# A change to a kernel

A Trainium2 kernel in raw Bass. Each change is traced through the code before it is run; then its result is given, and at the end why.

## The inputs

From the reference program:

~~~python
D_MODEL = 1024
BATCH = 1
SEQ = 512
DEPTH = 1
DEC_BATCH = 1
DEC_SEQ = 1024
PAST_LEN = 128
GRID_W = 64
N_Q_HEADS = 8
N_KV_HEADS = 2
GQA_GROUP = N_Q_HEADS // N_KV_HEADS
HEAD_DIM = 64
ATTN_WIDTH = N_Q_HEADS * HEAD_DIM
KV_WIDTH = N_KV_HEADS * HEAD_DIM
ROPE_THETA = 10000.0
Q_BLOCK = 128
M_HEADS = 4
M_HEAD_DIM = 128
M_WIDTH = M_HEADS * M_HEAD_DIM
M_CHUNK = 64
N_GATE_PRE = 4 * M_HEADS
D_FF = 2816
CONV_W = 3
EPS = 1e-6
IN_SIZES = (ATTN_WIDTH, KV_WIDTH, KV_WIDTH,
            M_WIDTH, M_WIDTH, M_WIDTH, M_WIDTH,
            N_GATE_PRE,
            D_MODEL, D_MODEL)
D_IN = ATTN_WIDTH + 2 * KV_WIDTH + 4 * M_WIDTH + N_GATE_PRE + 2 * D_MODEL
kernel_name = "hybrid_axial_gqa_mlstm_convffn_encoder"
_drawn_inputs = setup_inputs
def setup_inputs(seed: int = 0) -> dict:
    key = jax.random.key(seed)
    ks = jax.random.split(key, 24)
    f32 = jnp.float32
    def w(k, shape, fan_in):
        return jax.random.normal(k, shape, f32) * (fan_in ** -0.5)
    def gain(k, shape):
        return 1.0 + 0.05 * jax.random.normal(k, shape, f32)
    kb = jax.random.split(ks[17], 4)
    fbias = jnp.linspace(3.0, 6.0, M_HEADS, dtype=f32)
    b_if = jnp.concatenate([
        0.1 * jax.random.normal(kb[0], (M_HEADS,), f32),
        fbias + 0.1 * jax.random.normal(kb[1], (M_HEADS,), f32),
        0.1 * jax.random.normal(kb[2], (M_HEADS,), f32),
        fbias + 0.1 * jax.random.normal(kb[3], (M_HEADS,), f32)])
    b_if = jnp.tile(b_if[None], (DEPTH, 1))
    return {
        "x_prompt": jax.random.normal(ks[0], (BATCH, SEQ, D_MODEL), f32),
        "x_sample": jax.random.normal(ks[1], (DEC_BATCH, DEC_SEQ, D_MODEL), f32),
        "norm_mix_pre": gain(ks[2], (DEPTH, D_MODEL)),
        "w_in": w(ks[3], (DEPTH, D_MODEL, D_IN), D_MODEL),
        "b_if": b_if,
        "q_norm": gain(ks[4], (DEPTH, HEAD_DIM)),
        "k_norm": gain(ks[5], (DEPTH, HEAD_DIM)),
        "mlstm_norm": gain(ks[6], (DEPTH, M_WIDTH)),
        "w_attn_o": w(ks[7], (DEPTH, ATTN_WIDTH, D_MODEL), ATTN_WIDTH),
        "w_mlstm_o": w(ks[8], (DEPTH, M_WIDTH, D_MODEL), M_WIDTH),
        "w_out": w(ks[9], (DEPTH, D_MODEL, D_MODEL), D_MODEL),
        "norm_mix_post": gain(ks[10], (DEPTH, D_MODEL)),
        "norm_ffn_pre": gain(ks[11], (DEPTH, D_MODEL)),
        "w_up": w(ks[12], (DEPTH, D_MODEL, 2 * D_FF), D_MODEL),
        "conv_w": w(ks[13], (DEPTH, CONV_W, D_FF), CONV_W),
        "conv_b": 0.01 * jax.random.normal(ks[14], (DEPTH, D_FF), f32),
        "w_down": w(ks[15], (DEPTH, D_FF, D_MODEL), D_FF),
        "norm_ffn_post": gain(ks[16], (DEPTH, D_MODEL)),
    }
def setup_inputs(seed=0):
    import zlib
    import numpy as np
    out = dict(_drawn_inputs(seed))
    spreads = {}
    factors = {'q_norm': 8.0, 'k_norm': 8.0, 'conv_b': 8.0, 'mlstm_norm': 2.683}
    for name, (base, spread) in spreads.items():
        noise = np.random.default_rng([zlib.crc32(name.encode()), seed]).standard_normal(out[name].shape)
        drawn = base * np.exp(spread * noise) if base else spread * noise
        out[name] = __import__('jax').numpy.asarray(drawn.astype(out[name].dtype))
    for name, factor in factors.items():
        out[name] = (out[name] * factor).astype(out[name].dtype)
    return out
~~~

## The kernel

This version passes the check below. Parts that the changes do not touch are left out, as marked.

~~~python
from contextlib import ExitStack
import concourse.bass as bass
from concourse import mybir
F32 = mybir.dt.float32
F32R = mybir.dt.float32r
ACT = mybir.ActivationFunctionType
ALU = mybir.AluOpType
AX_X = mybir.AxisListType.X
P = 128
D = 1024
KD = D // P
SEG_TILES = (4, 8)
NT = sum(SEG_TILES)
TOK = NT * P
CH = 512
NCH = TOK // CH
# ... lines 17 to 22 left out
MH, MD = 4, 128
MW = MH * MD
# ... lines 25 to 31 left out
N_GATE = 4 * MH
COL_GA = COL_GATE + N_GATE
Q_SCALE = HEAD ** -0.5
NEG = -1.0e30
SEG_OF_CHUNK = [(0, 4), (4, 12), (4, 12)]
A_GROUPS = 4
def ring(i, c):
    return 2 * i + c, c % 2, i + c // 2
def mm3(pe, out, w_hi, w_lo, x_hi, x_lo, first, last, **kw):
    pe.matmul(out, w_hi, x_hi, start=first, stop=False, **kw)
    pe.matmul(out, w_lo, x_hi, start=False, stop=False, **kw)
    return pe.matmul(out, w_hi, x_lo, start=False, stop=last, **kw)
def norm_and_qkv(nc, k):
    with ExitStack() as ctx:
        def sb(name, shape, dt=F32):
            return ctx.enter_context(nc.sbuf_tensor(name, shape, dt))
        used = []
        def sem(name):
            used.append(ctx.enter_context(nc.semaphore(name)))
            return used[-1]
        fill = k.fill
        WQ = QKV + N_GATE
        wq_hi = sb("wqkv_hi", [P, KD, WQ], F32R)
        wq_lo = sb("wqkv_lo", [P, KD, WQ], F32R)
        raw = sb("wqkv_raw", [P, 4, WQ])
        gain = sb("mix_gain", [P, D])
        qk_gain = sb("qk_gain", [P, NHEADS_QK, HEAD])
        head_gain = sb("head_gain", [P, 2, HEAD])
        cos = sb("cos", [P, NT, HEAD // 2])
# ... lines 61 to 68 stand in the diff
        qk_n = sb("qk_n", [P, NHEADS_QK, HEAD])
        rot_a = sb("rot_a", [P, NHEADS_QK, HEAD // 2])
        rot_b = sb("rot_b", [P, NHEADS_QK, HEAD // 2])
        qk_r = sb("qk_r", [P, NHEADS_QK, HEAD])
        qkT_hi, qkT_lo = (sb(f"qkT_{s}", [P, 2, QK // P, P], F32R) for s in ("hi", "lo"))
        stat = sb("stat", [P, 8])
        qstat = sb("qstat", [P, 4, NHEADS_QK])
        pT2 = ctx.enter_context(nc.psum_tensor("pT", [P, 2, CH], F32))
        pT = pT2[:, :, :].rearrange("p b (a t) -> p (b a) t", t=P)
        fill.pZ = pT2
        pQ = ctx.enter_context(nc.psum_tensor("pQ", [P, 2, D], F32))
        pR = ctx.enter_context(nc.psum_tensor("pR", [P, KD, P], F32))
        gain_in, const_in = sem("mix_gain_in"), sem("const_in")
        w_in = [sem(f"qkv_w_in{b}") for b in range(4)]
        w_hi_done, w_split = sem("qkv_w_hi_done"), sem("qkv_w_split")
        x_in = [sem(f"x_in{b}") for b in range(2)]
        squared, rooted, rs_ready = sem("squared"), sem("rooted"), sem("rs_ready")
        x_scaled, x_turned = sem("x_scaled_s"), sem("x_turned")
        h_hi_done, h_lo_done = sem("h_hi_done"), sem("h_lo_done")
        h_out, v_out, qkT_out = ([sem(f"{n}{b}") for b in range(2)] for n in ("h_out", "v_out", "qkT_out"))
        qkv_done, qk_squared, qk_summed = sem("qkv_done"), sem("qk_squared"), sem("qk_summed")
        qk_rooted, qk_rs, qk_normed = sem("qk_rooted"), sem("qk_rs"), sem("qk_normed")
        v_copied, v_split, gates_placed = sem("v_copied"), sem("v_split_a"), sem("gates_placed")
        qk_gained, half_a, qk_rot = sem("qk_gained"), sem("half_a"), sem("qk_rot")
        qk_turned, qkT_copied, qkT_split = sem("qk_turned"), sem("qkT_copied"), sem("qkT_split")
        gates_kept, gates_zero = sem("gates_kept"), sem("gates_zero")
# ... lines 95 to 97 left out
        tile_of_h = [x.rearrange("(a p) t -> p a t", p=P) for x in (k.h_hi, k.h_lo)]
# ... lines 99 to 101 left out
        def h_tile(t):
            if t < CH // P:
                return fill.h_hi[:, 0:KD, cols(t)], fill.h_lo[:, 0:KD, cols(t)]
            return h_hi[t % 2][:, :, :], h_lo[t % 2][:, :, :]
# ... lines 106 to 164 left out
        def _(act):
# ... lines 166 to 181 left out
            def qk_stats(t):
# ... lines 183 to 195 left out
                act.activation(g_pad[:, b, :].rearrange("p (a d n) -> p d a n", a=2, d=2)[:, :, :, 0:MH],
# ... lines 197 to 210 left out
            act.dma_start(gain[:, :], k.norm_mix_pre.partition_broadcast(P)).then_inc(gain_in, 16)
# ... lines 212 to 241 left out
        def _(dve):
# ... lines 243 to 246 left out
            def scale(t):
# ... lines 248 to 253 left out
                dve.scalar_tensor_tensor(out=xs[:, b, :], in0=x_t[:, b, :], scalar=stat[:, 4 + b:5 + b],
                                         in1=gain[:, :], op0=ALU.mult, op1=ALU.mult).then_inc(x_scaled, 1)
# ... lines 256 to 259 left out
            def qk_norm(t):
# ... lines 261 to 272 left out
                dve.tensor_tensor(qk_n[:, :, :], pQ[:, b, 0:QK].rearrange("p (h d) -> p h d", d=HEAD),
                                  qstat[:, 2, :].unsqueeze(2).to_broadcast([P, NHEADS_QK, HEAD]),
                                  ALU.mult).then_inc(qk_normed, 1)
                dve.wait_ge(qk_normed, t + 1)
                dve.tensor_tensor(qk_n[:, :, :], qk_n[:, :, :], qk_gain[:, :, :], ALU.mult).then_inc(qk_gained, 1)
# ... lines 278 to 283 left out
            dve.wait_ge(gain_in, 16)
# ... lines 285 to 296 left out
            for h0, h1, g, factor in ((0, NQ, 0, Q_SCALE), (NQ, NHEADS_QK, 1, 1.0)):
                dve.tensor_scalar(qk_gain[:, h0:h1, :], head_gain[:, g:g + 1, :].to_broadcast([P, h1 - h0, HEAD]),
                                  factor, None, ALU.mult).then_inc(gain_scaled, 1)
# ... lines 300 to 316 left out
        def _(pool):
            pool.wait_ge(const_in, 64)
            for t in range(NT):
# ... lines 320 to 326 left out
                pool.tensor_tensor(rot_a[:, :, :], x0, c_row, ALU.mult).then_inc(half_a, 1)
                pool.tensor_tensor(rot_b[:, :, :], x1, s_row, ALU.mult).then_inc(half_a, 1)
# ... lines 329 to 334 left out
                pool.tensor_tensor(rot_a[:, :, :], x0, s_row, ALU.mult).then_inc(half_a, 1)
                pool.tensor_tensor(rot_b[:, :, :], x1, c_row, ALU.mult).then_inc(rot_free, 1)
# ... lines 337 to 366 left out
                pe.wait_ge(qk_rot, 2 * t + 2)
                pe.wait_ge(gates_placed, t + 1)
                if t:
                    pe.wait_ge(qkT_split, t)
                    pe.wait_ge(gates_kept, t)
                for a in range(QK // P):
                    pe.transpose(pR[:, a, :], qk_r[:, 2 * a:2 * a + 2, :].rearrange("p h d -> p (h d)"),
                                 k.ident[:, :])
                pe.transpose(pR[:, QK // P, :], g_pad[:, t % 2, :], k.ident[:, :]).then_inc(qk_turned, 1)
            turn_x(0)
            turn_x(1)
            project(0)
            for t in range(NT):
                if t + 2 < NT:
                    turn_x(t + 2)
                if t == NT - 1:
                    fill.run(pe, KD)
                    turn_qk(t - 1)
                else:
                    project(t + 1, t - 1 if t else None)
            fill.run(pe, KD)
            turn_qk(NT - 1)
            fill.run(pe, KD * A_GROUPS - fill.begun)
    return used
def units_by_slot(n, slots, front=0):
    out = [(i + 1) * (n - front) // slots - i * (n - front) // slots for i in range(slots)]
# ... lines 393 to 399 stand in the diff
        def sem(name):
            return ctx.enter_context(nc.semaphore(name))
        self.k, self.slots, self.pZ, self.begun, self.asked = k, self.SLOTS, None, 0, self.KEPT
# ... lines 403 to 415 stand in the diff
            out.append(list(range(done // KD, (done + n) // KD)))
            done += n
        return out
    def place(self, g):
        cc, i = divmod(g, self.PASS)
        return cc, cc // NCH * self.PASS + i
    def frees(self, j):
        cc, kt = divmod(j - self.slots, KD)
        return KD * ((cc + 1) * self.PASS - 1) + kt
    def load_w(self, sp, g):
        if g >= self.groups:
            return
        _, tile = self.place(g)
        col = COL_GA + (tile - 4 * MH) * P if tile >= 4 * MH else COL_M + tile * P
        if g >= 2:
            sp.wait_ge(self.split, g - 1)
        sp.dma_start(self.raw[:, g % 2], self.k.w_in.rearrange("(t p) n -> p t n", p=P)[:, :, col:col + P])\
          .then_inc(self.w_in[g % 2], 16)
    def load_h(self, sp, j):
        cc, kt = divmod(j, KD)
        c, s = cc % NCH, j % self.slots
        if j >= self.slots:
            c0, kt0 = divmod(j - self.slots, KD)
            if kt0 == KD - 1:
# ... lines 440 to 447 stand in the diff
            self.asked += 1
    def store(self, sp, g):
        cc, tile = self.place(g)
        c = cc % NCH
        sp.wait_ge(self.kept, g + 1)
        sp.dma_start(self.k.zT[tile * P:(tile + 1) * P, c * CH:(c + 1) * CH], self.z_st[:, g % self.OUT, :])\
          .then_inc(self.z_out[g % self.OUT], 16)
    def wait_stores(self, sp, groups):
        for b in range(self.OUT):
            sp.wait_ge(self.z_out[b], 16 * len(range(b, groups, self.OUT)))
    def high(self, act, g):
        if g >= self.groups:
            return
        act.wait_ge(self.w_in[g % 2], 16 * (g // 2 + 1))
        if g >= 2:
            act.wait_ge(self.product, g - 1)
        act.activation(self.w_hi[:, g % 2], self.raw[:, g % 2], ACT.Copy).then_inc(self.hi_done, 1)
    def low(self, dve, g):
        if g >= self.groups:
            return
        dve.wait_ge(self.hi_done, g + 1)
        dve.tensor_tensor(self.w_lo[:, g % 2], self.raw[:, g % 2], self.w_hi[:, g % 2].bitcast(F32),
                          ALU.subtract).then_inc(self.split, 1)
    def keep(self, act, g):
        act.wait_ge(self.product, g + 1)
        if g >= self.OUT:
            act.wait_ge(self.z_out[g % self.OUT], 16 * (g // self.OUT))
        act.activation(self.z_st[:, g % self.OUT, :], self.pZ[:, g % 2, :], ACT.Copy).then_inc(self.kept, 1)
    def unit(self, pe, x):
        g, kt = divmod(x, KD)
        cc, i = divmod(g, self.PASS)
        b, j = g % 2, KD * cc + kt
        s = j % self.slots
        if kt == 0:
            pe.wait_ge(self.split, g + 1)
            if g >= 2:
                pe.wait_ge(self.kept, g - 1)
# ... lines 485 to 491 stand in the diff
            done.then_inc(self.h_free, 1)
    def run(self, pe, n):
        for x in range(self.begun, self.begun + n):
            self.unit(pe, x)
        self.begun += n
def attention(nc, k):
    with ExitStack() as ctx:
        def sb(name, shape, dt=F32):
            return ctx.enter_context(nc.sbuf_tensor(name, shape, dt))
        used = []
        def sem(name):
            used.append(ctx.enter_context(nc.semaphore(name)))
            return used[-1]
        H2 = HEAD
        fill = k.fill
        fill.pZ = ctx.enter_context(nc.psum_tensor("pZ_a", [P, 2, CH], F32))
        UNITS = [(g, c, NQ // NKV * g + j) for g in range(NKV) for c in range(NCH) for j in range(NQ // NKV)]
        KT = [SEG_OF_CHUNK[c][1] - SEG_OF_CHUNK[c][0] for _, c, _ in UNITS]
        STEPS = [(u, s) for u in range(len(UNITS)) for s in range(KT[u] // 2)]
        NU, NS = len(UNITS), len(STEPS)
        FIRST = [STEPS.index((u, 0)) for u in range(NU)] + [NS]
        LEAD = 4
        PIECES = [[] for _ in range(NS + LEAD)]
        BEGUN = [0]
        for u in range(NU):
            at = range(FIRST[u - 1] - 3, FIRST[u] - 3) if u else range(-LEAD, -LEAD + 1)
# ... lines 518 to 522 left out
        DUE = units_by_slot(fill.groups // 2 * KD - START, NS + LEAD, front=6)
        ENDS = fill.ends(START, DUE + [sum(LAST_PART)])
        q_st, q_m = sb("q_stack", [P, 3, CH], F32R), sb("q_max", [P, 3, CH], F32R)
        k_st, k_m = sb("k_stack", [P, TOK], F32R), sb("k_low", [P, TOK], F32R)
# ... lines 527 to 536 left out
        gi, gf, t0, t1 = (sb(f"gate_{n}", [R, TOK]) for n in ("gi", "gf", "t0", "t1"))
# ... lines 538 to 559 left out
        def slots():
# ... lines 561 to 586 left out
        def _(sp):
            def load_q(u):
# ... lines 589 to 593 left out
                for dst, src in ((q_st[0:H2, b, :], k.qk_hi), (q_st[H2:P, b, :], k.qk_lo), (q_m[0:H2, b, :], k.qk_hi)):
                    sp.dma_start(dst.bitcast(F32), src[h * H2:(h + 1) * H2, cols]).then_inc(q_in[b], 16)
            def load_k(g, s):
                cols = slice(0, CH) if s == 0 else slice(CH, TOK)
                rows = slice((NQ + g) * H2, (NQ + g + 1) * H2)
                for dst, src in ((k_st[0:H2, cols], k.qk_hi), (k_st[H2:P, cols], k.qk_hi), (k_m[0:H2, cols], k.qk_lo)):
                    sp.dma_start(dst.bitcast(F32), src[rows, cols]).then_inc(kv_in[s], 16)
# ... lines 601 to 618 left out
            for q, g, dst in ((0, 0, bias_i), (0, 1, bias_f), (1, 2, bias_i), (1, 3, bias_f)):
                sp.dma_start(dst[32 * q:32 * q + MH, :],
                             k.b_if[g * MH:(g + 1) * MH].rearrange("(p a) -> p a", a=1)).then_inc(bias_in, 16)
            seg1, half_way = FIRST[NQ // NKV], FIRST[NU // 2]
            for i in slots():
# ... lines 624 to 626 left out
                if i == seg1:
                    sp.wait_ge(scored, 2 * seg1)
                    load_k(1, 0)
                    sp.wait_ge(weighed, seg1)
                    load_v(1, 0)
                if i == half_way - 1:
                    sp.wait_ge(scored, 2 * half_way)
                    load_k(1, 1)
                if i == half_way:
                    sp.wait_ge(weighed, half_way)
                    load_v(1, 1)
                for u in ending(i - 3):
                    store_a(u)
                for g in ended_before(i):
                    fill.load_w(sp, g + 4)
                    fill.store(sp, g)
                fill.load_ready(sp, START + sum(DUE[:i + LEAD]))
                if i == SCANS_FROM + 2 * 12:
                    sp.wait_ge(g_dve, 11)
                    for d in range(2):
                        sp.dma_start(k.negA[d * MH:(d + 1) * MH, :], gf[32 * d:32 * d + MH, :]).then_inc(scans_out, 16)
            for g in ended_before(NS):
                fill.load_w(sp, g + 4)
                fill.store(sp, g)
            fill.load_ready(sp, START + sum(DUE))
            store_a(NU - 1)
# ... lines 653 to 659 stand in the diff
        @block.gpsimd
        def _(pool):
            pool.memset(k_m[H2:H2 + 1, :].bitcast(F32), -1.0).then_inc(fixed, 1)
            pool.wait_ge(fixed, 1)
            pool.memset(ones[:, :], 1.0).then_inc(fixed, 1)
            pool.wait_ge(fixed, 2)
            for i, (u, s) in enumerate(STEPS):
                pool.wait_ge(exped, 2 * (i + 1))
                if s == 0:
                    if u >= 2:
                        pool.wait_ge(summed, u - 1)
                    pool.tensor_copy(acc[:, u % 2, :], probs[:, i % 2, :]).then_inc(added_up, 1)
                else:
                    pool.wait_ge(added_up, i)
                    pool.tensor_tensor(acc[:, u % 2, :], acc[:, u % 2, :], probs[:, i % 2, :], ALU.add).then_inc(added_up, 1)
        @block.scalar
        def _(act):
            def exp(i):
                if i >= 2:
                    act.wait_ge(lo_done, i - 1)
                    act.wait_ge(added_up, i - 1)
                for a in range(2):
                    act.wait_ge(scored, 2 * i + a + 1)
                    act.activation(probs[:, i % 2, a * CH:(a + 1) * CH], pS[:, a, :], ACT.Exp).then_inc(exped, 1)
            def keep_hi(i):
                act.wait_ge(exped, 2 * (i + 1))
# ... lines 686 to 712 left out
            for i in slots():
# ... lines 714 to 729 left out
            for bank, n0, n1 in halves:
                for d in range(2):
                    act.activation(k.floor[:, d, n0:n1, :],
                                   gate_banks[1][bank][:, 0:(n1 - n0) * R].rearrange("p (t r) -> p t r", r=R)[:, :, 32 * d:32 * d + MH],
# ... lines 734 to 736 left out
        def _(dve):
# ... lines 738 to 765 left out
            def invert(u):
# ... lines 767 to 771 left out
                dve.tensor_tensor(rwide[:, :, :], wide_ones, rinv[:, :].unsqueeze(2).to_broadcast([P, 4, P]),
                                  ALU.mult).then_inc(widened, 1)
            def normalise(u):
# ... lines 775 to 778 left out
                dve.tensor_tensor(o_out[:, u % 2, :], o_sum[:, u % 2, :], pD[0:H2, :], ALU.mult).then_inc(normed, 1)
            def scan(out_t, data1, op1, n):
                s0, s1 = ((0, SEG_TILES[0] * P), (SEG_TILES[0] * P, TOK))[n // 2]
                if n % 2 == 0:
                    dve.tensor_tensor_scan(out_t[0:32, s0:s1], g_ones[0:32, 0:s1 - s0], data1[0:32, s0:s1], 0.0,
                                           ALU.mult, op1).then_inc(g_dve, 1)
                else:
                    rev = slice(s1 - 1, s0 - 1 if s0 else None, -1)
                    dve.tensor_tensor_scan(out_t[32:64, rev], g_ones[32:64, 0:s1 - s0], data1[32:64, rev], 0.0,
                                           ALU.mult, op1).then_inc(g_dve, 1)
            def gate_scans(n):
# ... lines 790 to 802 left out
                elif n == 10:
                    dve.wait_ge(g_dve, 10)
                    dve.tensor_scalar(gf[:, :], t0[:, :], -1.0, None, ALU.mult).then_inc(g_dve, 1)
# ... lines 806 to 808 left out
            for dst in (bias_i, bias_f):
                dve.memset(dst[:, :], 0.0).then_inc(bias_zero, 1)
# ... lines 811 to 813 left out
            for i in slots():
# ... lines 815 to 837 left out
            for bank, n0, n1 in halves:
                for d in range(2):
                    last = dve.tensor_copy(k.a_col[:, d, n0:n1, :],
                                           gate_banks[0][bank][:, 0:(n1 - n0) * R].rearrange("p (t r) -> p t r", r=R)[:, :, 32 * d:32 * d + MH])
# ... lines 842 to 844 left out
        def _(pe):
# ... lines 846 to 911 left out
            for i in slots():
# ... lines 913 to 927 left out
                    turn_inverse(u)
                half_done = len(PIECES[i + LEAD]) // 2
                for u, p in PIECES[i + LEAD][:half_done]:
                    piece(u, p)
                project(due // 3)
                for u, p in PIECES[i + LEAD][half_done:]:
                    piece(u, p)
            project(LAST_PART[0])
            sums(NU - 1)
            project(LAST_PART[1])
            turn_inverse(NU - 1)
            project(LAST_PART[2])
            pe.wait_ge(exped, 2 * NS)
            pe.wait_ge(g_dve, 12)
            turn_gates(gi, gate_banks[0])
            turn_gates(t0, gate_banks[1])
    return used
def mlstm(nc, k):
    with ExitStack() as ctx:
        def sb(name, shape, dt=F32):
            return ctx.enter_context(nc.sbuf_tensor(name, shape, dt))
        used = []
        def sem(name):
            used.append(ctx.enter_context(nc.semaphore(name)))
            return used[-1]
        fill = k.fill
# ... lines 954 to 962 stand in the diff
        ones = sb("m_ones", [P, 2])
        w_all = sb("w_all", [P, RING, CH])
        w_hi, w_lo = sb("mw_hi", [P, RING, CH], F32R), sb("mw_lo", [P, RING, CH], F32R)
        w_sum = sb("w_sum", [P, 2, 2, CH])
        num = sb("h_num", [P, 2, CH])
# ... lines 968 to 974 stand in the diff
        pS = ctx.enter_context(nc.psum_tensor("pMS", [P, 2, CH], F32))
        pN = ctx.enter_context(nc.psum_tensor("pMN", [P, 2, CH], F32))
        pV = ctx.enter_context(nc.psum_tensor("pMV", [P, 2, 4, MD], F32))
        fixed, masked = sem("m_fixed"), sem("masked")
        raw_in, neg_in = [sem(f"m_raw_in{b}") for b in range(2)], [sem(f"neg_in{c}") for c in range(NCH)]
        hi_qk, split, a_ready = sem("m_hi"), sem("m_split"), sem("a_ready")
        v_turned, v_hi_done, v_split = sem("v_turned"), sem("v_hi_done"), sem("v_split")
        scored, decayed, multiplied = sem("m_scored"), sem("decayed"), sem("multiplied")
        hi_done, lo_done, weighed = sem("w_hi_done"), sem("w_lo_done"), sem("m_weighed")
        cleared, added_up = sem("w_sum_cleared"), sem("w_sum_added")
        den_done, den_read = sem("den_done"), sem("den_read")
        copied_f, copied_b, steps = sem("copied_f"), sem("copied_b"), sem("m_steps")
        h_turned, scaled, added = sem("h_turned"), sem("m_scaled"), sem("m_added")
        squared, rooted, n_scaled, n_turned, gated = (sem("n_squared"), sem("n_rooted"), sem("n_scaled"),
                                                      sem("n_turned"), sem("n_gated"))
        gain_in, gain_half, o_in, o_ready, gate_ready = (sem("m_gain_in"), sem("m_gain_half"), sem("o_in"),
                                                         sem("o_ready"), sem("o_gate_ready"))
        block = ctx.enter_context(nc.Block())
        STEPS = [(c, i) for c in range(NCH) for i in range(*SEG_OF_CHUNK[c])]
        ONE = []
        for s, (c, i) in enumerate(STEPS):
            r = i - 4 * c
            if r <= 3:
                ONE.append((s, 0, max(r, 0), 4, r if r >= 0 else None))
            if r >= 0:
                ONE.append((s, 1, 0, min(r, 3) + 1, r if r <= 3 else None))
        NS, NI = len(STEPS), len(ONE)
        LAST = [max(m for m, x in enumerate(ONE) if STEPS[x[0]][0] == c) for c in range(NCH)]
        ITEMS = [(n, m) for n in range(MH) for m in range(NI)]
        FIRST = [n * NI + min(m for m, x in enumerate(ONE) if x[0] == s) for n in range(MH) for s in range(NS)]
# ... lines 1005 to 1008 left out
        TAIL = GATE
# ... lines 1010 to 1013 left out
        SLOTS = len(ITEMS) + TAIL
        DUE = units_by_slot(fill.groups * KD - START - 2 * TAIL, len(ITEMS), front=18) + [2] * TAIL
# ... lines 1016 to 1025 left out
        def after(x, lag):
            return [j for j in range(NCH * MH) if last_of(j) + lag == x]
        def made_ready(x):
            n, m = divmod(x, NI)
            if m in PREPARE:
                j = NCH * n + PREPARE[m] + (NCH if PREPARE[m] == 0 else 0)
                return [j] if j < NCH * MH else []
            return []
        zrow = k.zT.rearrange("(a p) t -> a p t", p=P)
        @block.sync
        def _(sp):
            def load_qkv(j):
                n, c = divmod(j, NCH)
                if j >= 2:
                    sp.wait_ge(split, 2 * (j - 1))
                    sp.wait_ge(v_turned, j - 1)
                for x, a in enumerate((n, MH + n, 2 * MH + n)):
                    sp.dma_start(raw[:, j % 2, x, :], zrow[a, :, cut(c)]).then_inc(raw_in[j % 2], 16)
            def load_neg(j):
                n, c = divmod(j, NCH)
                if n:
                    sp.wait_ge(decayed, last_of(j - NCH) + 1)
                    sp.wait_ge(masked, sum(1 for x in DIAG if x <= last_of(j - NCH)))
                for d in range(2):
                    sp.dma_start(negA[:, d, cut(c)], k.negA[d * MH + n, cut(c)].partition_broadcast(P))\
                      .then_inc(neg_in[c], 16)
            def load_o(j):
                n, c = divmod(j, NCH)
# ... lines 1054 to 1064 stand in the diff
                  .then_inc(gain_in, 16)
            fill.load_ready(sp, START)
            for x in range(SLOTS):
                if x == NI:
                    sp.dma_start(k.early_a[:, :, :], k.aT.rearrange("(a p) t -> p a t", p=P)[:, :, cut(0)])\
                      .then_inc(k.early_in, 16)
                    for w, part in ((k.w_attn_o, 0), (k.w_mlstm_o, 1)):
                        sp.dma_start(k.early_wb[:, part * (MW // P):(part + 1) * (MW // P), :],
                                     w.rearrange("(t p) n -> p t n", p=P)[:, :, 0:P]).then_inc(k.early_in, 16)
                for j in after(x, 0):
                    load_o(j)
                for j in made_ready(x):
                    if 3 <= j + 2 < NCH * MH:
                        load_qkv(j + 2)
                for j in after(x, 1):
                    if j + NCH < NCH * MH:
                        load_neg(j + NCH)
                for g in ENDS[x - 1] if x else ():
                    fill.load_w(sp, g + 4)
                    fill.store(sp, g)
                fill.load_ready(sp, START + sum(DUE[:x]))
            for g in ENDS[-1]:
                fill.store(sp, g)
            fill.wait_stores(sp, fill.groups)
        @block.gpsimd
        def _(pool):
            pool.memset(ones[:, :], 1.0).then_inc(fixed, 1)
            pool.memset(power[:, :], -0.5).then_inc(fixed, 1)
            def mask(y):
# ... lines 1094 to 1099 left out
                if y >= MRING:
                    pool.wait_ge(decayed, DIAG[y - MRING] + 1)
                pool.tensor_tensor(negA_m[:, y % MRING, :], negA[:, d, t0:t0 + P], k.mask[:, d, :],
# ... lines 1103 to 1118 left out
            def gate(j):
                n = j // NCH
                pool.wait_ge(o_ready, j + 1)
                pool.wait_ge(gain_half, 1)
                pool.tensor_scalar(o_t[:, :], o_t[:, :], 1.0, half_gain[:, n:n + 1], ALU.add,
                                   ALU.mult).then_inc(gate_ready, 1)
            asked = 0
            for x in range(SLOTS):
# ... lines 1127 to 1131 left out
                for j in after(x, ROOT):
# ... lines 1133 to 1135 left out
                    pool.tensor_scalar(ss[:, :], ss[:, :], MD * EPS, None, ALU.add).then_inc(guarded, 1)
                    pool.wait_ge(guarded, j + 1)
                    pool.tensor_tensor(rs[:, :], ss[:, :], power[:, :], ALU.pow).then_inc(rooted, 1)
# ... lines 1139 to 1141 left out
        def _(act):
            def prepare(j):
# ... lines 1144 to 1148 left out
                act.activation(k_hi[:, cut(c)], raw[:, b, 1, :], ACT.Copy, scale=MD ** -0.5).then_inc(hi_qk, 1)
# ... lines 1150 to 1152 left out
            def decays(x):
# ... lines 1154 to 1163 left out
                if diag is not None:
                    y = DIAG.index(x)
                    act.wait_ge(masked, y + 1)
                    last = act.activation(w_all[:, x % RING, diag * P:(diag + 1) * P], negA_m[:, y % MRING, :],
# ... lines 1168 to 1185 left out
            def squares(j):
                act.wait_ge(added, j + 1)
                for b in range(4):
                    act.activation(part[:, 1, b, :], h_c[:, b, :], ACT.Square, accum_out=ss[:, b:b + 1]).then_inc(squared, 1)
# ... lines 1190 to 1193 left out
            for x in range(SLOTS):
# ... lines 1195 to 1210 left out
        def _(dve):
            def prepare(j):
# ... lines 1213 to 1217 left out
                dve.tensor_scalar(a_head[:, :, tiles], k.a_col[:, :, tiles, n], 1.0, None, ALU.mult).then_inc(a_ready, 1)
                dve.wait_ge(hi_qk, 2 * (j + 1))
                dve.scalar_tensor_tensor(out=k_lo[:, cut(c)], in0=raw[:, b, 1, :], scalar=MD ** -0.5,
                                         in1=k_hi[:, cut(c)].bitcast(F32), op0=ALU.mult,
# ... lines 1222 to 1227 left out
            def multiply(x):
# ... lines 1229 to 1233 left out
                dve.tensor_tensor(w_all[:, x % RING, cols], w_all[:, x % RING, cols],
                                  pS[:, (NS * n + s) % 2, cols], ALU.mult).then_inc(multiplied, 1)
# ... lines 1236 to 1246 left out
            def denominators(j):
# ... lines 1248 to 1253 left out
                dve.scalar_tensor_tensor(out=floor_c[:, 0, :, :], in0=den, scalar=-1.0, in1=den,
                                         op0=ALU.mult, op1=ALU.max).then_inc(steps, 1)
                dve.wait_ge(steps, 3 * j + 1)
                dve.tensor_tensor(floor_c[:, 1, :, :], floor_c[:, 0, :, :], k.floor[:, :, 4 * c:4 * c + 4, n],
                                  ALU.max).then_inc(steps, 1)
                dve.wait_ge(steps, 3 * j + 2)
                dve.reciprocal(floor_c[:, 2, :, :], floor_c[:, 1, :, :]).then_inc(steps, 1)
            def divide(j):
                n, c = divmod(j, NCH)
                dve.wait_ge(steps, 3 * j + 3)
                dve.wait_ge(h_turned, j + 1)
                if j:
                    dve.wait_ge(added, j)
                    dve.wait_ge(n_turned, j)
                for d in range(2):
                    dve.tensor_tensor(part[:, d, :, :], pV[:, d, :, :],
                                      floor_c[:, 2, d, :].unsqueeze(2).to_broadcast([P, 4, MD]),
                                      ALU.mult).then_inc(scaled, 1)
                dve.wait_ge(scaled, 2 * j + 2)
                dve.tensor_tensor(h_c[:, :, :], part[:, 0, :, :], part[:, 1, :, :],
                                  ALU.add).then_inc(added, 1)
            def norm(j):
                dve.wait_ge(rooted, j + 1)
                dve.tensor_tensor(part[:, 0, :, :], h_c[:, :, :], rs[:, :].unsqueeze(2).to_broadcast([P, 4, MD]),
                                  ALU.mult).then_inc(n_scaled, 1)
            def gate(j):
                n, c = divmod(j, NCH)
                dve.wait_ge(n_turned, j + 1)
                dve.wait_ge(gate_ready, j + 1)
                dve.tensor_tensor(k.m_T[:, n, cut(c)], pV[:, 1, :, :].rearrange("p b d -> p (b d)"), o_t[:, :],
# ... lines 1284 to 1292 stand in the diff
                    keep_lo(x)
                for j in after(x, DIVIDE):
                    divide(j)
                if x < len(ITEMS):
                    for j in made_ready(x):
                        prepare(j)
                if x:
                    for g in ENDS[x - 1]:
                        fill.low(dve, g + 2)
                for j in after(x, NORM):
                    norm(j)
                for j in after(x, GATE):
                    gate(j)
                for j in after(x, SUMS):
                    keep_num(j)
                for j in after(x, DENOMINATOR):
                    denominators(j)
            dve.wait_ge(gated, NCH * MH)
        @block.tensor
        def _(pe):
            def project(n):
                fill.run(pe, n)
            def prepare(j):
                n, c = divmod(j, NCH)
                b = j % 2
                pe.wait_ge(raw_in[b], 48 * (j // 2 + 1))
                if j:
                    pe.wait_ge(v_split, j)
                divided = sum(1 for y in range(NCH * MH) if last_of(y) + TURN <= ready_at[j])
# ... lines 1322 to 1386 left out
            for x in range(SLOTS):
# ... lines 1388 to 1392 left out
                else:
# ... lines 1394 to 1398 left out
                    if FIRST[t] == x and t + 2 < NS * MH:
# ... lines 1400 to 1407 left out
def late_half(nc, k):
    with ExitStack() as ctx:
# ... lines 1410 to 1412 left out
        TH, RING, XR = TOK // 2, 4, 4
# ... lines 1414 to 1416 left out
            def sb(name, shape, dt=F32):
                return stack.enter_context(nc.sbuf_tensor(name, shape, dt))
            return sb
        with ExitStack() as tokens:
# ... lines 1421 to 1423 left out
            U_hi, U_lo = (sb(f"branch_{s}_f32", [P, KD, TOK]) for s in ("hi", "lo"))
# ... lines 1425 to 1432 left out
        with ExitStack() as tokens:
# ... lines 1434 to 1436 left out
            X_hi, X_lo = (sb(f"branch_{s}", [P, KD, TOK], F32R) for s in ("hi", "lo"))
            with ExitStack() as first:
                sb = allocate(first)
                wo_hi0, wo_lo0 = sb("wo_hi0", [P, KD, CH], F32R), sb("wo_lo0", [P, KD, CH], F32R)
                x_t = sb("xr_t", [P, 2, D])
                o_raw = sb("o_raw", [P, 2, D])
                with ExitStack() as only_merge:
                    sb = allocate(only_merge)
                    sig = sb("sig", [P, 2, 2, TOK])
# ... lines 1446 to 1448 left out
                    m_st = sb("m_st", [P, 2, TOK])
# ... lines 1450 to 1465 left out
        sb = allocate(ctx)
        sb("under_tokens", [P, 3 * D])
        down_all = sb("wd_all", [P, 2, KD * TOK // D, D])
# ... lines 1469 to 1489 left out
        mT_hi_done, mT_split = sem("mT_hi_done"), sem("mT_split")
        wo_in, wo_hi_done, wo_split = [sem(f"wo_in{b}") for b in range(4)], sem("wo_hi_done"), sem("wo_split")
        gain_in, m_in, x_in = sem("o_gain_in"), [sem(f"o_raw_in{b}") for b in range(2)], [sem(f"xr_in{b}") for b in range(2)]
# ... lines 1493 to 1604 left out
        def x_row(n):
            which, c = CHUNKS[n] if n < NP else (1, KD * TOK // D - 2)
# ... lines 1607 to 1620 left out
        def _(sp):
# ... lines 1622 to 1627 left out
            def load_sig(f):
                if f >= 2:
                    sp.wait_ge(mixed, 2 * NCH * (f - 1))
                for g in range(2):
                    sp.dma_start(sig[:, f % 2, g, :], zv[4 * MH + g * KD + f, :, :]).then_inc(sig_in[f % 2], 16)
# ... lines 1633 to 1671 left out
            for g, dst in ((k.norm_mix_post, post), (k.norm_ffn_pre, pre)):
                sp.dma_start(dst[:, :], g.partition_broadcast(P)).then_inc(gain_in, 16)
# ... lines 1674 to 1903 left out
        def _(act):
# ... lines 1905 to 1933 left out
            def m_hi(c, rows):
                act.activation(X_hi[:, KB + rows.start:KB + rows.stop, cut(c)], k.m_T[:, rows, cut(c)],
# ... lines 1936 to 2099 left out
        def _(dve):
# ... lines 2101 to 2115 left out
            def mix(f, c):
# ... lines 2117 to 2123 left out
                dve.tensor_tensor(m_st[:, f % 2, cut(c)], merged(at, 0), sig[:, f % 2, 0, cut(c)],
                                  ALU.mult).then_inc(mixed, 1)
                dve.tensor_tensor(gated[:, at % 2, :], merged(at, 1), sig[:, f % 2, 1, cut(c)],
                                  ALU.mult).then_inc(mixed, 1)
# ... lines 2128 to 2144 left out
            def post_norm(t):
# ... lines 2146 to 2148 left out
                dve.scalar_tensor_tensor(out=pN[:, :], in0=pY[:, t % 2, :], scalar=stat[:, 2:3], in1=post[:, :],
                                         op0=ALU.mult, op1=ALU.mult).then_inc(normed, 1)
# ... lines 2151 to 2158 left out
                dve.scalar_tensor_tensor(out=row[:, :], in0=x_t[:, t % 2, :], scalar=stat[:, 5:6], in1=pre[:, :],
                                         op0=ALU.mult, op1=ALU.mult).then_inc(h_scaled, 1)
# ... lines 2161 to 2164 left out
            def m_lo(c, rows, made):
                dve.wait_ge(mT_hi_done, made)
                at = slice(KB + rows.start, KB + rows.stop)
                dve.tensor_tensor(X_lo[:, at, cut(c)], k.m_T[:, rows, cut(c)], X_hi[:, at, cut(c)].bitcast(F32),
# ... lines 2169 to 2199 left out
            dve.wait_ge(gain_in, 32)
# ... lines 2201 to 2218 left out
            def convolve(f, c, done, first):
                for w in range(CONV_W):
                    tap, x = taps[:, w, f:f + 1], gate[:, c * CH + w:c * CH + w + CH]
                    b = f % 2 if done is one_conv else c
                    if w == 0:
                        dve.tensor_scalar(conv[:, b, :], x, tap, None, ALU.mult).then_inc(done, 1)
                    else:
                        dve.wait_ge(done, first + w)
                        dve.scalar_tensor_tensor(out=conv[:, b, :], in0=x, scalar=tap, in1=conv[:, b, :], op0=ALU.mult,
                                                 op1=ALU.add).then_inc(done, 1)
            def one_multiply(f):
# ... lines 2230 to 2233 left out
                dve.tensor_tensor(acts[:, f % 2, :], gelu[:, f % 2, :], pF[:, 2 * (f % 2) + 1, :], ALU.mult).then_inc(one_act, 1)
# ... lines 2235 to 2273 left out
            def pair_multiply(f):
                dve.wait_ge(val1, f + 1)
                for c in range(2):
# ... lines 2277 to 2279 left out
                    dve.tensor_tensor(act_of(f, c), act_of(f, c), gelu[:, c, :], ALU.mult).then_inc(pair_act, 1)
# ... lines 2281 to 2343 left out
            def invert(n):
# ... lines 2345 to 2348 left out
                dve.scalar_tensor_tensor(out=y, in0=y, scalar=f_stat[:, 2, n:n + 1], in1=f_gain, op0=ALU.mult,
                                         op1=ALU.mult).then_inc(scaled, 1)
# ... lines 2351 to 2355 left out
            def first_gain(t):
                dve.wait_ge(half_squared, t + 1)
                y = y_sum[:, UPPER[t], 0:CH]
                dve.tensor_tensor(y, y, f_gain[:, 0:CH], ALU.mult).then_inc(half_gained, 1)
            def finish_upper(t):
# ... lines 2361 to 2367 left out
                rs = f_stat[:, 1, n:n + 1]
                dve.scalar_tensor_tensor(out=y1, in0=y1, scalar=rs, in1=f_gain[:, CH:D], op0=ALU.mult,
                                         op1=ALU.mult).then_inc(scaled, 1)
                dve.scalar_tensor_tensor(out=y0, in0=y0, scalar=rs, in1=x_row(n)[:, 0:CH], op0=ALU.mult,
# ... lines 2372 to 2552 left out
def encoder_block(nc, x, norm_mix_pre, w_in, b_if, q_norm, k_norm, mlstm_norm_w, w_attn_o, w_mlstm_o, w_out,
# ... lines 2554 to 2561 left out
    k.v_hi, k.v_lo = (scratch(f"v_{s}_scratch", (TOK, NKV * HEAD)) for s in ("hi", "lo"))
    k.qk_hi, k.qk_lo = (scratch(f"qkT_{s}_scratch", (QK, TOK)) for s in ("hi", "lo"))
    k.h_hi, k.h_lo = (scratch(f"hT_{s}_scratch", (D, TOK)) for s in ("hi", "lo"))
    k.aT = scratch("aT_scratch", (MW, TOK))
    k.zT = scratch("zT_scratch", (4 * MW + 2 * D, TOK))
    k.negA = scratch("negA_scratch", (2 * MH, TOK))
    k.acts = scratch("acts_scratch", (7, NFF // 2, P, TOK // 2))
    k.mergedT, k.x1 = scratch("mergedT_scratch", (D, TOK)), scratch("x1_scratch", (TOK, D))
    with ExitStack() as ctx:
        def sb(stack, name, shape, dt=F32):
            return stack.enter_context(nc.sbuf_tensor(name, shape, dt))
# ... lines 2573 to 2577 left out
        with ExitStack() as mix:
            k.early_a, k.early_wb = sb(mix, "early_a", [P, MW // P, CH]), sb(mix, "early_wb", [P, 2 * MW // P, P])
            k.a_col = sb(mix, "a_col", [P, 2, NT, MH])
            k.floor = sb(mix, "floor", [P, 2, NT, MH])
            k.fill = Projection(nc, mix, k)
            with ExitStack() as proj:
                k.gates = sb(proj, "gates", [P, TOK])
# ... lines 2585 to 2599 left out
def kernel(**inputs):
# ... lines 2601 to 2614 left out
    args.append(nc.dram_tensor("out_y", (TOK, D), F32, kind="ExternalOutput").ap())
# ... lines 2616 to 2619 left out
~~~

## The check

Each version is built for the chip and then run in the instruction-level simulator with its race detector on. The run must end, and the outputs must be finite and agree with the reference within bounds. A version can fail by a data race, a semaphore race, a deadlock, NaN or inf, wrong values, a read of memory that it has not written, or a refusal by the build. The simulator fills memory that was never written with NaN and refuses most reads of bytes that still belong to an earlier tile.

## Change 1, to the kernel above

~~~diff
--- before.py
+++ after.py
@@ -61,8 +61,8 @@
         sin = sb("sin", [P, NT, HEAD // 2])
         x_t = sb("x_t", [P, 2, D])
         xs = sb("x_scaled", [P, 2, D])
-        h_hi = [sb(f"h_hi{b}", [P, KD, P], F32R) for b in range(2)]
-        h_lo = [sb(f"h_lo{b}", [P, KD, P], F32R) for b in range(2)]
+        h_hi, h_lo = ([a[:, 2 * b:2 * b + 2, :].rearrange("p a (k t) -> p (a k) t", t=P) for b in range(2)]
+                      for a in (fill.more_hi, fill.more_lo))
         qk_sq = sb("qk_sq", [P, NHEADS_QK, HEAD])
         v_hi, v_lo = sb("v_st_hi", [P, 2, NKV * HEAD], F32R), sb("v_st_lo", [P, 2, NKV * HEAD], F32R)
         g_pad = sb("gate_cols", [P, 2, P])
@@ -393,7 +393,7 @@
     out[0] += front
     return out
 class Projection:
-    RAW, OUT, SLOTS, PASS = 2, 4, 10, 16
+    RAW, OUT, SLOTS, PASS = 2, 4, 12, 16
     def __init__(self, nc, ctx, k):
         def sb(name, shape, dt=F32):
             return ctx.enter_context(nc.sbuf_tensor(name, shape, dt))
@@ -403,13 +403,19 @@
         self.groups = 2 * NCH * self.PASS
         self.raw = sb("win_raw", [P, 2, KD, P])
         self.w_hi, self.w_lo = sb("win_hi", [P, 2, KD, P], F32R), sb("win_lo", [P, 2, KD, P], F32R)
-        self.h_hi, self.h_lo = sb("hT_hi", [P, self.slots, CH], F32R), sb("hT_lo", [P, self.slots, CH], F32R)
+        self.h_hi, self.h_lo = sb("hT_hi", [P, KD, CH], F32R), sb("hT_lo", [P, KD, CH], F32R)
+        more = self.slots - KD
+        self.more_hi, self.more_lo = sb("hT_more_hi", [P, more, CH], F32R), sb("hT_more_lo", [P, more, CH], F32R)
         self.z_st = sb("z_st", [P, self.OUT, CH])
         self.w_in, self.z_out = [sem(f"win_in{b}") for b in range(2)], [sem(f"z_out{b}") for b in range(self.OUT)]
         self.h_in = [sem(f"hT_in{b}") for b in range(self.slots)]
         self.hi_done, self.split = sem("win_hi_done"), sem("win_split")
         self.product, self.kept, self.h_free = sem("z_product"), sem("z_kept"), sem("hT_free")
     KEPT = KD
+    def h_slot(self, s):
+        if s < KD:
+            return self.h_hi[:, s, :], self.h_lo[:, s, :]
+        return self.more_hi[:, s - KD, :], self.more_lo[:, s - KD, :]
     def ends(self, start, units):
         out, done = [], start
         for n in units:
@@ -440,8 +446,8 @@
                 sp.wait_ge(self.product, (c0 + 1) * self.PASS)
             else:
                 sp.wait_ge(self.h_free, (KD - 1) * c0 + kt0 + 1)
-        for x, dst in ((self.k.h_hi, self.h_hi), (self.k.h_lo, self.h_lo)):
-            sp.dma_start(dst[:, s, :].bitcast(F32), x[kt * P:(kt + 1) * P, c * CH:(c + 1) * CH]).then_inc(self.h_in[s], 16)
+        for x, dst in zip((self.k.h_hi, self.k.h_lo), self.h_slot(s)):
+            sp.dma_start(dst.bitcast(F32), x[kt * P:(kt + 1) * P, c * CH:(c + 1) * CH]).then_inc(self.h_in[s], 16)
     def load_ready(self, sp, done):
         while self.asked < 2 * NCH * KD and (self.asked < self.slots or self.frees(self.asked) < done):
             self.load_h(sp, self.asked)
@@ -485,7 +491,7 @@
         if i == 0 and j >= self.KEPT:
             pe.wait_ge(self.h_in[s], 32 * (j // self.slots + (0 if s < self.KEPT else 1)))
         done = mm3(pe, self.pZ[:, b, :], self.w_hi[:, b, kt, :], self.w_lo[:, b, kt, :],
-                   self.h_hi[:, s, :], self.h_lo[:, s, :], kt == 0, kt == KD - 1)
+                   *self.h_slot(s), kt == 0, kt == KD - 1)
         if kt == KD - 1:
             done.then_inc(self.product, 1)
         elif i == self.PASS - 1:
@@ -653,7 +659,6 @@
             for g in ENDS[-1]:
                 fill.load_w(sp, g + 4)
                 fill.store(sp, g)
-            fill.wait_stores(sp, fill.groups // 2)
             for b in range(2):
                 sp.wait_ge(a_out[b], 16 * (NU // 2))
             sp.wait_ge(scans_out, 32)
@@ -954,9 +959,10 @@
         fill.pZ = ctx.enter_context(nc.psum_tensor("pZ_m", [P, 2, CH], F32))
         RING, MRING = 3, 4
         raw = sb("m_raw", [P, 2, 3, CH])
+        negA_m = sb("negA_masked", [P, MRING, P])
+        h_c = sb("h_chunk", [P, 4, MD])
+        k.m_T = sb("m_T", [P, MH, TOK])
         negA = sb("negA_rows", [P, 2, TOK])
-        negA_m = sb("negA_masked", [P, MRING, P])
-        k.m_T = sb("m_T", [P, MH, TOK])
         q_hi, q_lo = sb("mq_hi", [P, TOK], F32R), sb("mq_lo", [P, TOK], F32R)
         k_hi, k_lo = sb("mk_hi", [P, TOK], F32R), sb("mk_lo", [P, TOK], F32R)
         v_hi, v_lo = sb("mv_hi", [P, NT, MD], F32R), sb("mv_lo", [P, NT, MD], F32R)
@@ -968,7 +974,7 @@
         floor_c = sb("floor_c", [P, 4, 2, 4])
         part = sb("h_part", [P, 2, 4, MD])
         a_head = sb("a_head", [P, 2, NT])
-        h_c, ss, rs = sb("h_chunk", [P, 4, MD]), sb("n_squares", [P, 4]), sb("n_rs", [P, 4])
+        ss, rs = sb("n_squares", [P, 4]), sb("n_rs", [P, 4])
         power, guarded = sb("n_power", [P, 4]), sem("n_guarded")
         gain, half_gain = sb("m_gain", [P, MH]), sb("m_half_gain", [P, MH])
         o_t = sb("o_gate", [P, CH])
@@ -1054,11 +1060,13 @@
                 if j:
                     sp.wait_ge(gated, j)
                 sp.dma_start(o_t[:, :], zrow[3 * MH + n, :, cut(c)]).then_inc(o_in, 16)
+            fill.wait_stores(sp, 2 * fill.PASS)
             load_qkv(0)
             load_neg(0)
             load_qkv(1)
             load_neg(1)
             load_neg(2)
+            fill.wait_stores(sp, fill.groups // 2)
             load_qkv(2)
             for n in range(MH):
                 sp.dma_start(gain[:, n:n + 1], k.mlstm_norm[n * MD:(n + 1) * MD].rearrange("(p a) -> p a", a=1))\
@@ -1284,9 +1292,10 @@
                                   ALU.mult).then_inc(gated, 1)
             prepare(0)
             multiply(0)
-            dve.wait_ge(gain_in, 16 * MH)
-            dve.tensor_scalar(half_gain[:, :], gain[:, :], 0.5 * MD ** 0.5, None, ALU.mult).then_inc(gain_half, 1)
             for x in range(SLOTS):
+                if x == 2:
+                    dve.wait_ge(gain_in, 16 * MH)
+                    dve.tensor_scalar(half_gain[:, :], gain[:, :], 0.5 * MD ** 0.5, None, ALU.mult).then_inc(gain_half, 1)
                 if x + 1 < len(ITEMS):
                     multiply(x + 1)
                 if x < len(ITEMS):
~~~

### Trace

1. Hunks in order.
- Norm staging `h_hi`, `h_lo` become views of `fill.more_hi/lo`.
- `SLOTS` goes from 10 to 12, so `h_in` has 12 semaphores.
- `hT_hi/lo` is cut to KD=8 slots, with a 4-slot `more` pair. `h_slot(s)` selects between them.
- `load_h` and `unit` use `h_slot`.
- Attention's last `wait_stores(48)` goes.
- In mlstm, `negA_m`, `h_c` and `k.m_T` are allocated before `negA`.
- mlstm's SP waits for stores 32, then 48 before `load_qkv(2)`.
- DVE computes `half_gain` at x == 2.

2. View shape. `a[:, 2*b:2*b+2, :]` is [128, 2, 512]. Splitting 512 as (k=4, t=128) and merging (a k) gives 8 rows at stride 128, because 512 = 4*128. The result is [P, 8, 128] F32R, the old shape. b=0 takes slots 8 and 9, b=1 takes 10 and 11. The generator yields two lists, for hi and lo, so the unpacking is right. Partitions stay in dim 0.

3. Do units running in the norm phase read staging bytes? `A_GROUPS` = 4 gives units 0..31, so cc=0, j=kt=0..7 and s=0..7. `h_slot` returns `h_hi[:, s, :]`, which is never `more`. Tiles 0..3 go to `fill.h_hi[:, 0:KD, cols(t)]`, the whole new 8-slot tensor, so pass 0 reads the bytes it read before.

4. When is slot 8 first loaded? `asked` starts at KEPT=8. The printed `load_ready` calls stand in attention and mlstm, after the norm block. That block's tail, including the `h_out` waits, is left out, as is the rest of its SP body. An attention load of j=8..11 over staging needs the outbound DMAs of tiles 10 and 11 to be finished. The old staging was released at this same boundary, and its DRAM copy is reloaded in attention, but the waiting line is not printed. This stays a residual.

5. Load counts with 12 slots. j=8: s=8, wait 32*(0+1)=32, first load of that slot. j=12: s=0, wait 32*1, the first DMA pair into slot 0, since pass 0 was made in place. j=20: s=8, wait 64, second pair. j=24: s=0, wait 64, second pair. The last, j=47: s=11, wait 32*(3+1)=128, for loads 11, 23, 35, 47. All agree.

6. Freeing. j=12 replaces j=0: c0=0, kt0=0, wait `h_free` >= 1, given at unit 120. j=19 replaces j=7: wait `product` >= 16, the end of pass 0. j=20 replaces j=8: c0=1, wait `h_free` >= 8, the first increment of pass 1. The arithmetic uses `slots` throughout. A second load of a slot always follows the last matmul on the first.

7. Could SP and PE block each other with the new order? Last use of j-12 to first use of j is 12 units: j=20 waits on unit 248 and is first used at 260. Before it was 10. `load_ready` issues while `frees(asked) < done`, so each call reaches at least as far ahead of PE as before. The slot x=1 store in mlstm, ahead of its `load_ready`, sees more operands already loaded. SP waits only on units below `done`, which belong to earlier slots. The change loosens the cycle.

8. Removed attention wait. Groups 0..47 write z tiles 0..15 for chunks 0, 1 and 2, 16 groups each. `load_qkv(0)` reads tiles 0, 4, 8 of chunk 0, written by groups below 16. `load_qkv(1)` reads chunk 1, groups 16..31. `wait_stores(sp, 32)` waits each `z_out[b]` >= 128. Can group 32's engine increments fill in for group 28's? `keep(32)` waits `z_out[0]` >= 128, and SP issues store 32 only after `kept` >= 33. One store per semaphore is in flight, so 128 means eight whole stores. This respects the Trainium skill's DMA page, which warns about two DMAs sharing one semaphore.

9. Chunk 2 is read by `load_qkv(2)`, after `wait_stores(48)`, which needs 192 each. Later `load_o` is on SP behind that wait. `load_neg` reads `negA`, still covered by `scans_out` >= 32 at attention's end. `z_st` belongs to `fill`, so a store in flight over the boundary reads live bytes, and `keep(48)` waits `z_out[0]` >= 192 before overwriting buffer 0.

10. DVE move. `gain` arrives after `load_qkv(2)`, which waits `split` >= 2 and `v_turned` >= 1. Both come from preparing head 0 chunk 0, ahead of the DVE loop. At x == 2 DVE can therefore wait on `gain_in` 64 without feeding itself. The four loads share one semaphore, and only the full total is awaited. Pool's reader waits `gain_half` >= 1 and works at `last_of(0)` plus a lag, well after slot 2. `fill.low` at x=1 now precedes this wait, which only helps.

11. Space. Fill grows by 2*2*2048 = 8192 bytes per partition. Norm drops 16384 of staging, so it shrinks by 8192. mix:
- early 8192+4096
- columns 384+384
- weights 24576
- h 49152
- `z_st` 8192
- total 94976

mlstm:
- raw, negA, negA_m, m_T: 12288+12288+2048+24576 = 51200
- q/k/v: 36864
- ones and w: 8+6144+12288 = 18440
- w_sum, num: 12288
- floor_c, part: 128+4096
- a_head, h_c: 96+2048
- ss, rs, power, gains: 48+32
- o_t: 2048
- total 127288

The sum is 222264, plus the base B from omitted lines (ident and mask). 224 KiB is 229376, which leaves 7112 less B. The old total of 214072+B already passed 212992, so the 16 KiB scratch does not bind here. If ident (512) and mask (1024) are all of B, 5576 remain. Attention's total cannot be formed.

12. Address of `k.m_T`, read in `late_half` after mlstm's stack closes. Old: B + 86784 + 26624 = B+113408. New: B + 94976 + 12288 + 2048 + 2048 = B+111360, ending at B+135936. Late, `under_tokens` is 12288, the size of `early_a` plus `early_wb`. If the token tensors start there, X_hi/X_lo take 98304 and end at B+110592. `m_T` clears them by 768 bytes. Without `h_c` below it, it would start at B+109312 and be overwritten. It then lies under `wo_hi0` (to B+126976) and `wo_lo0` (to B+143360), the pair that covered the old address. Its first row now reaches kt 0 of `wo_hi0`, which was free before. The order of writes to `wo_hi0` against `m_lo` is left out, as are the U-stage tensors above the tokens.

13. The other moved tensors: `negA_m` is written by Pool before `masked`, `h_c` by `divide` before `added`. Neither reads unwritten bytes. Two more semaphores leave the printed counts below the 256 on the core, of which some are reserved.

14. Weighing. No printed line fails. The riskiest new access is `load_qkv(0)` reading zT while later stores may fly, closed by `wait_stores(sp, 2 * fill.PASS)` and the per-buffer wait in `keep`. Residual risks are the shifted `m_T` under late tensors, then the staging alias at the norm boundary, then space. A pass is expected.

Verdict before the run: it passes the check (chance of passing: 77 in 100).

### Result

The version passed the check. It also gave the right result on a Trainium2 chip.

## Why change 1 passed

A near version failed with a data race:

~~~text
RaceCondition: Single-core race (core 0)
READ(m_T) without proper synchronization with prior op WRITE(xr_t) that updates a_in1 to 16, but this READ only waited on a_in1 >= 0 since its last clear or decrement (12 increments before that are not counted). The prior op is SDMA packets on HWDGE queue of SP (qSPDynamicHW) engines 0,1,2,3,4,5,6,7,8,9,10,11,12,13,14,15 (#577 on engine 0).
Prior Instruction I-14436 :  SP DMACopy out=[dt.float32@xr_t_set:[[2048, 128], [512, 4], [1, 512]]] in=[dt.float32@aT_scratch_set+512:[[1536, 128], [196608, 4], [1, 512]]] queue=qSPDynamicHW mode=Copy oob_is_err=True cce_op=AluOpType.bypass single_packet=False ant_dge_precooked=True  update:S[a_in1]+=16
[cut]
~~~

From that version to this one:

~~~diff
--- before.py
+++ after.py
@@ -960,7 +960,8 @@
         RING, MRING = 3, 4
         raw = sb("m_raw", [P, 2, 3, CH])
+        negA_m = sb("negA_masked", [P, MRING, P])
+        h_c = sb("h_chunk", [P, 4, MD])
+        k.m_T = sb("m_T", [P, MH, TOK])
         negA = sb("negA_rows", [P, 2, TOK])
-        negA_m = sb("negA_masked", [P, MRING, P])
-        k.m_T = sb("m_T", [P, MH, TOK])
         q_hi, q_lo = sb("mq_hi", [P, TOK], F32R), sb("mq_lo", [P, TOK], F32R)
         k_hi, k_lo = sb("mk_hi", [P, TOK], F32R), sb("mk_lo", [P, TOK], F32R)
@@ -974,5 +975,5 @@
         part = sb("h_part", [P, 2, 4, MD])
         a_head = sb("a_head", [P, 2, NT])
-        h_c, ss, rs = sb("h_chunk", [P, 4, MD]), sb("n_squares", [P, 4]), sb("n_rs", [P, 4])
+        ss, rs = sb("n_squares", [P, 4]), sb("n_rs", [P, 4])
         power, guarded = sb("n_power", [P, 4]), sem("n_guarded")
         gain, half_gain = sb("m_gain", [P, MH]), sb("m_half_gain", [P, MH])
~~~

The easiest break is the address of `k.m_T`, which `late_half` still reads after mlstm's stack has closed and its own tensors lie over it. `SLOTS` 10 to 12 grows `fill` by 8192 bytes per partition, lifting what mlstm allocates above it.

B is the base left out, and tokens are taken to start at B+12288. Then `X_hi`/`X_lo` end at B+110592, `wo_hi0`/`wo_lo0` at B+143360, and `xr_t` (8192 bytes) at B+151552. The kernel before the change had `m_T` at B+113408 to B+137984, clear of `xr_t`.

The near version kept `raw`, `negA`, `negA_m`, `m_T`: B+121600 to B+146176. That is 2816 bytes into `xr_t`, where the message shows I-14436 writing from `aT_scratch`, unordered with `READ(m_T)`.

Here `negA_m`, `h_c`, `m_T` precede `negA`, giving B+111360 to B+135936. It ends 7424 bytes below `xr_t`; `h_c` keeps its start 768 above `X_lo`.

The deciding rule comes from the message: an SP DMA's write and a later engine read of the same bytes need a wait between them. The addresses come from the code. The weights' order against `m_lo` is left out; the checker accepted it.

The trace in hindsight. The forecast was right. Step 12 decided it: it computed `m_T` at B+111360 to B+135936 and saw why `h_c` lies below. It stopped at `wo_lo0` and never set the end against `xr_t`, the edge the near version crossed, nor asked where the unchanged order would put it. No step that the verdict rests on is false, but step 7 states the smallest gap as if it held for every load: it is 12 units where `j` and `j-12` are one pass apart, as for j=20, and 132 where they are two apart, as for j=16 to 19. Steps 4 and 12 rested on left-out lines, as did the base B in step 11. The result settles in the checker the staging boundary, the order of the late weights against `m_lo`, and the space doubt. The chip run gave the right result too, which shows no fault there but does not prove every ordering.

To carry over. When a buffer allocated early grows, recompute both ends of every later tensor that is read after its stack closes, and set them against each tensor the next phase places over those bytes, DMA destinations included.
